# A change to a kernel

A Trainium2 kernel in raw Bass. Each change is traced through the code before it is run; then its result is given, and at the end why.

## The inputs

From the reference program:

~~~python
D_MODEL = 2048
BATCH = 1
SEQ = 256
DEPTH = 2
DEC_BATCH = 1
DEC_SEQ = 32
PAST_LEN = 512
CHUNK = 64
Q_BLOCK = 128
HEAD_DIM = 128
N_HEADS = D_MODEL // HEAD_DIM
H_A = N_HEADS // 2
KV_A = max(H_A // 4, 1)
H_B = N_HEADS - H_A
H_C = N_HEADS // 2
H_D = N_HEADS - H_C
IDX_HEADS = 8
IDX_DIM = 64
TOPK_MAX = 256
T5_BUCKETS = 32
T5_MAX_DIST = 128
D_LEFT_CHUNKS = 8
D_BAND_LEFT = D_LEFT_CHUNKS * CHUNK
D_REL_CLIP = 128
D_FF = 4 * D_MODEL
MIX_WIDTH = N_HEADS * HEAD_DIM
EVEN_SIZES = (H_A * HEAD_DIM, KV_A * HEAD_DIM, KV_A * HEAD_DIM, IDX_HEADS * IDX_DIM, IDX_DIM, IDX_HEADS,
              H_B * HEAD_DIM, H_B * HEAD_DIM, H_B * HEAD_DIM, H_B)
ODD_SIZES = (H_C * HEAD_DIM, H_C * HEAD_DIM, H_C * HEAD_DIM, H_D * HEAD_DIM, H_D * HEAD_DIM, H_D * HEAD_DIM)
EVEN_WIDTH = sum(EVEN_SIZES)
ODD_WIDTH = sum(ODD_SIZES)
N_EVEN = (DEPTH + 1) // 2
N_ODD = DEPTH // 2
EPS = 1e-6
NEG_INF = -1e30
F32 = jnp.float32
kernel_name = "hybrid_streaming_encoder_step"
~~~

The reference program's inputs, by name, type and shape:

~~~text
x_prompt: float32 [1, 256, 2048]
x_sample: float32 [1, 32, 2048]
cache_a_k: float32 [1, 1, 512, 2, 128]
cache_a_v: float32 [1, 1, 512, 2, 128]
cache_a_kidx: float32 [1, 1, 512, 64]
cache_b_k: float32 [1, 1, 512, 8, 128]
cache_b_v: float32 [1, 1, 512, 8, 128]
cache_b_logf: float32 [1, 1, 512, 8]
cache_c_k: float32 [1, 1, 512, 8, 128]
cache_c_v: float32 [1, 1, 512, 8, 128]
cache_d_k: float32 [1, 1, 512, 8, 128]
cache_d_v: float32 [1, 1, 512, 8, 128]
attn_norm: float32 [2, 2048]
mlp_norm: float32 [2, 2048]
w_in_even: float32 [1, 2048, 5200]
w_out_even: float32 [1, 2048, 2048]
w_in_odd: float32 [1, 2048, 6144]
w_out_odd: float32 [1, 2048, 2048]
a_q_norm: float32 [1, 128]
a_k_norm: float32 [1, 128]
b_q_norm: float32 [1, 128]
b_k_norm: float32 [1, 128]
forget_bias: float32 [1, 8]
t5_bias: float32 [32, 8]
d_q_norm: float32 [1, 128]
d_k_norm: float32 [1, 128]
d_rel_bias: float32 [1, 257, 8]
w_up: float32 [2, 2048, 8192]
w_down: float32 [2, 8192, 2048]
~~~

## The kernel

This version passes the check below. Parts that the changes do not touch are left out, as marked.

~~~python
from contextlib import ExitStack
import numpy as np
import concourse.bass as bass
from concourse import mybir
ALU = mybir.AluOpType
ACT = mybir.ActivationFunctionType
AX = mybir.AxisListType
F32 = mybir.dt.float32
F32R = mybir.dt.float32r
P = 128
D = 2048
KT = D // P
TP, TS = 256, 32
T = TP + TS
L = 512 + TS
PAST = 512
H = 8
# ... lines 18 to 24 left out
TOP_P, TOP_S = min(256, TP // 4), min(256, L // 4)
CHUNK = 64
SCALE = HD ** -0.5
REL0 = L - 1
REL = REL0 + TP
GF = 2
CK = 4
CH = KT // CK
CW = CK * GF * P
QUARTERS = 4
IN_A, SMALL_G, IN_B, OUT_G, QG = 8, 1, 12, 8, 16
G_INA = 0
G_SMALL = G_INA + IN_A
G_INB = G_SMALL + SMALL_G
G_OUT0 = G_INB + IN_B
G_MLP0 = G_OUT0 + OUT_G
G_INC = G_MLP0 + QUARTERS * QG
G_IND = G_INC + IN_B
G_OUT1 = G_IND + IN_B
G_MLP1 = G_OUT1 + OUT_G
NG = G_MLP1 + QUARTERS * QG
E_OUT0, E_OUT1 = OUT_G, 2 * OUT_G
HALF_CH = CH // 2
PH = {
    "A": dict(nkv=KV_A, f0=0),
    "B": dict(nkv=H, f0=8),
    "C": dict(nkv=H, f0=0),
    "D": dict(nkv=H, f0=8),
# ... lines 53 to 65 stand in the diff
W_TIES = W_PICK + ROUNDS_P
W_PICK_S = [5, 6, 7, 8, 9, 10, 11, 31, 32, 33, 34, 35, 36, 37, 37, 38, 38]
assert len(W_PICK_S) == ROUNDS_S
W_TIES_S = W_PICK_S[-1] + 1
W_SPREAD = W_TIES_S + 3
HALVES = ((0, TP), (TP, P))
WIDE = TP + P
def jobs_at(ph, w, late_p=0, late_s=None):
    late_s = late_p if late_s is None else late_s
    return [n for n in range(JOBS) if START[ph][n] == w - (late_p if n < H else late_s)]
def norm_pairs_at(ph, w):
    if ph == "C":
        return []
    if ph == "A":
        return [w - W_NORM_A] if W_NORM_A <= w < W_NORM_A + 5 else []
    return [4 + 2 * w, 5 + 2 * w] if w < 2 else []
def early_pair_at(ph, w):
    return [w - W_EARLY[ph]] if W_EARLY[ph] <= w < W_EARLY[ph] + 4 else []
def early_v_at(ph, w):
    i = w - W_EARLY[ph] - 4
    return [2 * i, 2 * i + 1] if 0 <= i < 4 else []
def v_heads_at(ph, w):
    if ph == "A":
        return [w - W_V_A] if W_V_A <= w < W_V_A + KV_A else []
    return list(range(4 * w, 4 * w + 4)) if ph == "C" and w < 2 else []
def build(nc, ins, outs):
    with ExitStack() as ctx:
# ... lines 93 to 95 left out
        def sem(name):
            if name not in sems:
                sems[name] = ctx.enter_context(nc.semaphore(name))
            return sems[name]
# ... lines 100 to 118 left out
        ident = sb("ident", [P, P])
        ones = sb("ones", [P, P])
        upto = sb("upto", [P, P])
        fold = sb("fold", [P, TS])
        rep = sb("rep", [TS, P])
# ... lines 124 to 135 left out
        neg_cum = sb("neg_cum", [H, TP + L])
# ... lines 137 to 141 left out
        ps = ctx.enter_context(nc.psum_tensor("ps", [P, 8, 512], F32))
# ... lines 143 to 148 left out
        def q_tiles(ph, h, n=1):
# ... lines 150 to 153 left out
        def pair_squares(ph, i):
            return sqs_dq[i % 2] if ph == "D" and i >= 4 else sqs[i % 2]
        def v_tile(ph, h):
            return proj[:, 10 + h, :] if ph == "A" else proj[:, 16 + h, :] if ph == "C" else v_bd[:, h, :]
# ... lines 158 to 163 left out
        pt = [scr[:, 640 * i:640 * i + 640] for i in range(2)]
# ... lines 165 to 168 left out
        probs = [tmp[:, 544 * i:544 * i + 544] for i in range(2)]
        addend = [acc[:, 544 * i:544 * i + 544] for i in range(2)]
        v_new, k_past, v_past = {}, {}, {}
        for ph in PH:
            n = PH[ph]["nkv"]
            m = 2 if ph == "A" else 4
            at, k_at, v_at = {"A": (1280, 2048, 3072), "B": (4096, 1280, 7168), "C": (1280, 4352, 6400),
                              "D": (4096, 1280, 7168)}[ph]
            v_new[ph] = scr[:, at:at + 3 * n * HD].rearrange("p (b h d) -> p b h d", b=3, h=n)
            k_past[ph] = s3(k_at, m, PAST)
            v_past[ph] = scr[:, v_at:v_at + m * PAST].rearrange("p (b h d) -> p b h d", b=4, h=m)
        mask_b, mask_bs = scr[:, 9216:9216 + WIDE], scr[:, 9728:9728 + L]
        mask_d = scr[:, 9216:9216 + WIDE]
        ik_p, ik_s = s3(4096, 2, TP), s3(4608, 2, L)
        relu = [scr[:, 5696 + 544 * i:5696 + 544 * i + 544] for i in range(2)]
        score, work = s3(6784, 2, TP), s3(7296, 2, TP)
        score_s, work_s, equal_s = scr[0:TS, 7808:8352], scr[0:TS, 8352:8896], scr[0:TS, 7168:7168 + L]
        sel, sel_s = s3(8896, 2, TP), scr[:, 9408:9408 + L]
# ... lines 187 to 207 left out
        hid_at = {"A": 0, "B": JOBS, "mlp0": 2 * JOBS, "C": 2 * JOBS + 32, "D": 3 * JOBS + 32, "mlp1": 4 * JOBS + 32}
        stored_at = {"A": 3 * 16, "B": 3 * 16, "C": 2 * 16, "D": 2 * 16}
# ... lines 210 to 222 left out
        def _(pe):
# ... lines 224 to 227 left out
            def out_pair(base, lead, half, j, window=None):
                e = base + lead + OUT_G * half + j
                pe.wait_ge(evacuated, e - 1)
                for i in range(HALF_CH):
                    c = base * CH + (OUT_G * half + j) * HALF_CH + i
                    pe.wait_ge(low_ready, c + 1)
                    for k2 in range(CK):
                        k = 8 * half + CK * i + k2
                        high, low = HID(k)
                        for f in range(GF):
# ... lines 238 to 241 left out
                            pe.matmul(out, wh, low, start=False, stop=False)
# ... lines 243 to 252 left out
            def group(n, odd, moving, tiles=GF, rows=P, ready=None, apart=False, lead=0, window=None):
                if not isinstance(n, int) or n >= 2:
                    pe.wait_ge(evacuated, n - 1 + lead)
                for kk in range(CH):
# ... lines 257 to 259 left out
                    for k2 in range(CK):
                        k = kk * CK + k2
                        high, low = moving(k)
                        for f in range(tiles):
# ... lines 264 to 269 left out
                            pe.matmul(out_low, wh, low, start=k == 0 and apart, stop=False)
# ... lines 271 to 317 left out
            def norm_sums(ph, i):
# ... lines 319 to 324 left out
                elif i < 4:
                    b = 4
                    pe.wait_ge(sem("A_s_read" if ph == "B" else "C_s_read"), H if ph == "B" else JOBS)
# ... lines 328 to 336 left out
            def turn_v(ph, h):
# ... lines 338 to 340 left out
                elif ph in "BD":
                    b = 6 + h % 2
                    if h == 0:
                        pe.wait_ge(hid_low_ready, hid_at["A"] + H if ph == "B" else hid_at["C"] + JOBS)
                    if h >= 2:
                        pe.wait_ge(sem(ph + "_v_copied"), h - 1)
                else:
                    b = 4 + h % 4
                    if h >= 4:
                        pe.wait_ge(sem(ph + "_v_copied"), h - 3)
                    if ph == "C" and h == 4:
                        pe.wait_ge(evacuated, G_INC + E_OUT0 + IN_B)
                v = v_tile(ph, h)
                pe.transpose(ps[:, b, 0:128], v[:, 0:128], ident[:, :])
                pe.transpose(ps[:, b, 128:256], v[:, 128:256], ident[:, :])
                pe.transpose(ps[0:TS, b, 256:384], v[:, 256:288], ident[:, :]).then_inc(sem(ph + "_v_turned"), 1)
            def prelude(ph, w):
                for h in v_heads_at(ph, w):
                    turn_v(ph, h)
                for i in norm_pairs_at(ph, w):
                    norm_sums(ph, i)
            def early(ph, w):
                for i in early_pair_at(ph, w):
                    norm_sums(ph, i)
                for h in early_v_at(ph, w):
# ... lines 366 to 375 stand in the diff
                    b = 4 + n % 2
                    q, k = q_tiles(ph, n)[:, 0, :], k_tile(ph, n // REP if ph == "A" else n)
                    for (at, keys), queries in zip(HALVES, (q[:, P:TP], q[:, 0:P])):
                        last = pe.matmul(ps[:, b, at:at + keys], queries, k[:, 0:keys], start=True, stop=ph != "B")
                        if ph == "B":
                            last = pe.matmul(ps[:, b, at:at + keys], ident[0:H, n:n + 1].to_broadcast([H, P]),
                                             neg_cum[:, 0:keys], start=False, stop=True)
# ... lines 383 to 388 stand in the diff
                    for j in range(4):
                        h = 4 * u + j
                        q = q_tiles(ph, h)[:, 0, TP:T]
                        kp, kn = (k_past[ph][:, u, :], u) if ph == "A" else (k_past[ph][:, j, :], h)
                        pairs_ = [(q, kp, k_tile(ph, kn)[:, TP:T])]
                        if ph == "B":
                            pairs_.append((ident[0:H, h:h + 1].to_broadcast([H, TS]), neg_cum[:, TP:TP + PAST],
                                           neg_cum[:, TP + PAST:TP + L]))
                        for m, (lhs, past, new) in enumerate(pairs_):
                            flags = dict(start=m == 0, stop=m == len(pairs_) - 1)
# ... lines 399 to 411 stand in the diff
                    pe.transpose(ps[:, 6, 128:256], p[:, 0:128], ident[:, :])
# ... lines 413 to 427 stand in the diff
                    v = v_new[ph][:, :, n // REP if ph == "A" else n, :]
                    pe.matmul(ps[:, 7, 0:TP], v[:, 0, :], w[:, 0:TP], start=True, stop=False)
                    last = pe.matmul(ps[:, 7, P:TP], v[:, 1, :], w[:, TP:TP + P], start=False, stop=True)
                else:
                    u = n - H
                    pe.wait_ge(sem(ph + "_v_past"), 16 * (u + 1) if ph != "A" else 16)
                    if ph == "A":
                        for b in range(4):
                            pe.matmul(ps[:, 7, 0:P], v_past[ph][:, b, u, :], w[:, b * P:b * P + P],
                                      start=b == 0, stop=False)
                        last = pe.matmul(ps[:, 7, 0:P], v_new[ph][0:TS, 2, u, :], w[0:TS, PAST:PAST + P],
                                         start=False, stop=True)
                    else:
                        for j in range(4):
                            out = ps[:, 7, TS * j:TS * j + TS]
                            for b in range(4):
                                pe.matmul(out, v_past[ph][:, b, j, :], w[:, b * P + TS * j:b * P + TS * j + TS],
                                          start=b == 0, stop=False)
                            last = pe.matmul(out, v_new[ph][0:TS, 2, 4 * u + j, :],
# ... lines 447 to 459 stand in the diff
                pe.wait_ge(evacuated, G_SMALL + 1)
                pe.transpose(ps[:, 6, 0:SMALL], small[:, 0:P], ident[0:SMALL, 0:SMALL])
                pe.transpose(ps[:, 6, SMALL:2 * SMALL], small[:, P:TP], ident[0:SMALL, 0:SMALL])
                pe.transpose(ps[0:TS, 6, 2 * SMALL:3 * SMALL], small[:, TP:T], ident[0:SMALL, 0:SMALL])
                for j in range(4):
                    last = pe.matmul(ps[32 * j:32 * j + 32, 6, 3 * SMALL:3 * SMALL + 2], small[:, TP:T],
                                     ident[0:SMALL, IDX_D + j:IDX_D + j + 5:4], start=True, stop=True)
                last.then_inc(sem("A_iw_turned"), 1)
            def dots(x):
                i, m = x // 4, x % 4
                pe.wait_ge(sem("A_relu"), max(2, x + 1))
                pe.matmul(ps[:, 4 + x % 2, :], proj[:, 12 + m, i * P:i * P + P],
                          ik_p.rearrange("p a b -> p (a b)"), start=True, stop=True).then_inc(sem("A_dots"), 1)
            def sample_dots(u):
                if u == 0:
                    pe.wait_ge(sem("A_ik_set"), 1)
                    pe.wait_ge(sem("A_ik_moved"), 64)
                else:
                    pe.wait_ge(sem("A_relu"), u)
                for j in range(4):
                    h = 4 * u + j
                    q = proj[:, 12 + h // 2, TP:T]
                    pe.matmul(flat[32 * j:32 * j + 32, 2048:2048 + PAST], q, ik_s[:, h % 2, 0:PAST],
                              start=True, stop=True)
                    last = pe.matmul(flat[32 * j:32 * j + 32, 2048 + PAST:2048 + L], q, ik_s[:, h % 2, PAST:L],
                                     start=True, stop=True)
                last.then_inc(sem("A_dots"), 1)
            def fold_quads():
                pe.wait_ge(sem("A_iw_copied"), 1)
                for u in range(2):
                    pe.wait_ge(sem("A_weighted"), u + 1)
                    pe.matmul(flat[0:TS, 3072:3072 + PAST], fold[:, :], relu[u][:, 0:PAST], start=u == 0, stop=u == 1)
                    last = pe.matmul(flat[0:TS, 3072 + PAST:3072 + L], fold[:, :], relu[u][:, PAST:L],
                                     start=u == 0, stop=u == 1)
                last.then_inc(sem("A_scores_s"), 1)
            def spread():
                pe.wait_ge(sem("A_chosen"), 1)
                pe.wait_ge(sem("A_pt_copied"), H)
                pe.wait_ge(hid_low_ready, hid_at["A"] + H)
                pe.wait_ge(sem("B_v_copied"), H)
                pe.matmul(flat[:, 3072:3072 + PAST], rep[:, :], score_s[:, 0:PAST], start=True, stop=True)
                pe.matmul(flat[:, 3072 + PAST:3072 + L], rep[:, :], score_s[:, PAST:L], start=True, stop=True)\
                  .then_inc(sem("A_spread"), 1)
            def window_a(w):
                attend("A", w)
                prelude("A", w)
                early("B", w)
# ... lines 507 to 518 left out
            def window_b(w):
                prelude("B", w)
                attend("B", w)
            def window_c(w):
                prelude("C", w)
                for n in jobs_at("C", w, 3, 4):
                    values("C", n)
                for n in jobs_at("C", w, 3):
                    if n >= H:
                        later_rest(n)
                for n in jobs_at("C", w, 2):
                    later(n)
                for n in jobs_at("C", w):
                    sticks(n)
                early("D", w)
            def window_d(w):
                prelude("D", w)
                attend("D", w)
            def forget():
# ... lines 538 to 546 left out
                for j in range(4):
                    out = ps[32 * j:32 * j + 32, 4, 2 * H:2 * H + 2]
                    for b in range(4):
                        pe.matmul(out, ones[:, 0:TS], lf_past[:, b, j:j + 5:4], start=b == 0, stop=False)
                    pe.matmul(out, upto[0:TS, 0:TS], lf[0:TS, 2, j:j + 5:4], start=False, stop=True)
# ... lines 552 to 560 left out
                out = ps[0:H, 7, 0:TS]
                for a in range(4):
                    pe.matmul(out, lf_past[:, a, :], ones[:, 0:TS], start=a == 0, stop=False)
                pe.matmul(out, lf[0:TS, 2, :], upto[0:TS, 0:TS], start=False, stop=True).then_inc(sem("B_cum"), 1)
            def sticks(n):
# ... lines 566 to 575 left out
                else:
# ... lines 577 to 579 left out
                    for j in range(4):
                        q = proj[:, 4 * u + j, TP:T]
                        for b in range(4):
                            at = 2048 + b * P + TS * j
                            pe.matmul(flat[:, at:at + TS], k_past["C"][:, j, b * P:b * P + P], q, start=True, stop=True)
                    pe.matmul(flat[:, 2560:2560 + P], proj[:, 8, 0:P], proj[:, 4 * u:4 * u + 4, TP:T],
                              start=True, stop=True)
                    for j in range(4):
                        at = 2560 + TS * j
                        last = pe.matmul(flat[0:TS, at:at + TS], proj[:, 8 + 4 * u + j, TP:T],
# ... lines 590 to 617 left out
            phase_beside(G_INB, 0, window_a, WINDOWS["A"])
            out_half(G_OUT0, 0, 0, hid_at["A"] + JOBS, window_b, WINDOWS["B"])
            out_half(G_OUT0, 0, 1, hid_at["B"] + JOBS)
            mlp(G_MLP0, "mlp0", E_OUT0, 1)
            pairs(G_INC, IN_B, X, x_tiles(2), lead=E_OUT0, window=sum_after(2, 1))
            phase_beside(G_IND, E_OUT0, window_c, WINDOWS["C"])
            out_half(G_OUT1, E_OUT0, 0, hid_at["C"] + JOBS, window_d, WINDOWS["D"])
            out_half(G_OUT1, E_OUT0, 1, hid_at["D"] + JOBS)
            mlp(G_MLP1, "mlp1", E_OUT1, 3)
        @block.scalar
        def _(act):
# ... lines 629 to 638 left out
            def gain_high(i, j, n=None):
# ... lines 640 to 642 left out
                for f in (0, 1):
                    last = act.activation(x_high[:, bass.ds(j * 2 + f, 1), :], resid[:, bass.ds(j * 2 + f, 1), :],
                                          ACT.Copy, scale=gains[:, i, bass.ds(j * 2 + f, 1)])
# ... lines 646 to 676 left out
            def rsqrt(ph, i):
                act.wait_ge(sem(ph + "_sums"), i + 1)
                if i >= 2:
                    act.wait_ge(sem(ph + "_normed"), i - 1)
                b = 6 if ph == "A" else 4 if i < 4 else 4 + 2 * (i % 2)
                act.activation(rss[i % 2], ps[:, b:b + 2, 0:T], ACT.Ln, bias=eps[:, :], scale=1.0 / HD)\
                   .then_inc(sem(ph + "_ln"), 1)
                act.wait_ge(sem(ph + "_ln"), i + 1)
                act.activation(rss[i % 2], rss[i % 2], ACT.Exp, scale=-0.5).then_inc(sem(ph + "_rsqrt"), 1)
            def copy_v(ph, h):
                act.wait_ge(sem(ph + "_v_turned"), h + 1)
                b = 4 + h % 4 if ph == "C" else 6 + h % 2
                act.activation(v_new[ph][:, 0:2, h, :], ps[:, b, 0:256].rearrange("p (b d) -> p b d", b=2), ACT.Copy)
                act.activation(v_new[ph][0:TS, 2, h, :], ps[0:TS, b, 256:384], ACT.Copy)\
                   .then_inc(sem(ph + "_v_copied"), 1)
            def prelude(ph, w):
                for h in v_heads_at(ph, w):
                    copy_v(ph, h)
                for i in norm_pairs_at(ph, w):
                    rsqrt(ph, i)
            def early(ph, w):
                for i in early_pair_at(ph, w):
                    rsqrt(ph, i)
                for h in early_v_at(ph, w):
                    copy_v(ph, h)
            def exps(ph, n):
                act.wait_ge(sem(ph + "_logits"), n + 1)
                p, r = probs[n % 2], n % 2
                if n < H:
                    act.activation(p[:, 0:TP], p[:, 0:TP], ACT.Exp, bias=nmax[:, r, 0:1], accum_out=total[:, r, 0:1])
                    act.activation(p[:, TP:WIDE], p[:, TP:WIDE], ACT.Exp, bias=nmax[:, r, 1:2],
                                   accum_out=total[:, r, 1:2]).then_inc(sem(ph + "_exps"), 1)
                else:
                    act.activation(p[:, 0:L], p[:, 0:L], ACT.Exp, bias=nmax[:, r, 0:1], accum_out=total[:, r, 0:1])\
                       .then_inc(sem(ph + "_exps"), 1)
            def pt_copy(ph, n):
# ... lines 713 to 727 stand in the diff
                act.wait_ge(sem(ph + "_mixed"), n + 1)
                f0 = PH[ph]["f0"]
                if n < H:
                    act.activation(hid(True, f0 + n)[:, 0, 0:TP], ps[:, 7, 0:TP], ACT.Copy).then_inc(hid_high_ready, 1)
                else:
                    f = f0 + 4 * (n - H)
                    act.activation(hid(True, f, 4)[:, :, TP:T], ps[:, 7, 0:P].rearrange("p (j t) -> p j t", j=4),
                                   ACT.Copy).then_inc(hid_high_ready, 1)
            def attend(ph, w):
# ... lines 737 to 745 stand in the diff
                if x >= 2:
                    act.wait_ge(sem("A_weighted_p"), x - 1)
                else:
                    act.wait_ge(sem("A_scores_s"), 1)
                act.activation(relu[x % 2][:, 0:512], ps[:, 4 + x % 2, :], ACT.Relu).then_inc(sem("A_relu"), 1)
            def sample_relu(u):
                act.wait_ge(sem("A_dots"), 1 + u)
                act.activation(relu[u][:, 0:L], flat[:, 2048:2048 + L], ACT.Relu).then_inc(sem("A_relu"), 1)
            def forget():
                act.wait_ge(sem("B_bf"), 1)
                act.activation(lf_t[:, :, :], lf[:, :, :], ACT.Abs).then_inc(sem("B_lf_act"), 1)
                act.wait_ge(sem("B_lf_act"), 1)
                act.activation(lf_t[:, :, :], lf_t[:, :, :], ACT.Exp, scale=-1.0).then_inc(sem("B_lf_act"), 1)
                act.wait_ge(sem("B_lf_act"), 2)
                act.activation(lf_t[:, :, :], lf_t[:, :, :], ACT.Ln, bias=one[:, :]).then_inc(sem("B_lf_act"), 1)
            def before(ph):
                def run(w):
                    for n in jobs_at(ph, w, 1):
                        exps(ph, n)
                return run
            def window_a(w):
                prelude("A", w)
                if W_DOTS <= w < W_DOTS + 8:
# ... lines 769 to 774 left out
                early("B", w)
            def window_b(w):
                prelude("B", w)
                attend("B", w)
            def window_d(w):
                prelude("D", w)
                attend("D", w)
# ... lines 782 to 793 left out
            def weights_c(w):
                for n in jobs_at("C", w, 3, 4):
# ... lines 796 to 798 left out
            def window_c(w):
                prelude("C", w)
                for n in jobs_at("C", w, 3, 4):
                    mixed_high("C", n)
                for n in jobs_at("C", w):
                    softplus_part(n)
                early("D", w)
# ... lines 806 to 811 left out
            act.dma_start(ident[:, :], ins["c_ident"]).then_inc(consts, 16)
# ... lines 813 to 835 left out
            chunks_beside(G_INB, IN_WINDOWS, before("A"), window_a, WINDOWS["A"])
            chunks_beside(G_OUT0, OUT_WINDOWS, before("B"), window_b, WINDOWS["B"])
# ... lines 838 to 851 left out
            chunks_beside(G_IND, IN_WINDOWS, weights_c, window_c, WINDOWS["C"])
            chunks_beside(G_OUT1, OUT_WINDOWS, before("D"), window_d, WINDOWS["D"])
# ... lines 854 to 859 left out
        def _(dve):
# ... lines 861 to 865 left out
            def low(n, kk):
                dve.wait_ge(high_ready, n * CH + kk + 1)
                if not isinstance(n, int) or n * CH + kk >= 2:
                    dve.wait_ge(chunk_used, n * CH + (kk - 1))
                dve.tensor_tensor(w_low[:, kk % 2, :], raw[:, kk, :], w_high[:, kk % 2, :].bitcast(F32), ALU.subtract)\
                   .then_inc(low_ready, 1)
            def before(n, last=False, i_norm=None):
                low(n, 2)
                low(n, 3)
                if i_norm is not None:
                    norm(i_norm)
                if not last:
                    low(n + 1, 0)
                dve.wait_ge(chunk_used, (n + 1) * CH)
            rb = rinv[:, :].unsqueeze(1).to_broadcast([P, 2, T])
            def evac_in(n, odd, at, i_norm=None):
                before(n, i_norm=i_norm)
                dve.tensor_tensor(proj[:, bass.ds(at, 2), :], ps[:, 2 * odd:2 * odd + 2, 0:T], rb, ALU.mult)\
                   .then_inc(evacuated, 1)
                low(n + 1, 1)
            def evac_apart(n, odd, out, rows=P, first=False):
                if first:
                    low(1, 0)
                    dve.wait_ge(chunk_used, CH)
                    low(1, 1)
                    norm(0)
                else:
                    before(n)
                    low(n + 1, 1)
                tiles = out.shape[1]
                both = tmp2[0:rows, 0:tiles, :]
                dve.wait_ge(low_sums, n + 1)
                dve.tensor_tensor(both, ps[0:rows, 2 * odd:2 * odd + tiles, 0:T], both, ALU.add).then_inc(summed, 1)
                dve.wait_ge(summed, n + 1)
                dve.tensor_tensor(out, both, rinv[0:rows, :].unsqueeze(1).to_broadcast([rows, tiles, T]), ALU.mult)\
                   .then_inc(evacuated, 1)
            def evac_up(n, lead, odd, j, t, i_norm=None):
# ... lines 903 to 911 stand in the diff
                                  ALU.subtract).then_inc(hid_low_ready, 1)
            def HH(t):
                return t + HH_BASE[0]
            HH_BASE = [0]
            def evac_add(n, odd, j, last=False):
                before(n, last)
                r = resid[:, bass.ds(j * 2, 2), :]
                dve.tensor_tensor(r, r, ps[:, 2 * odd:2 * odd + 2, 0:T], ALU.add).then_inc(evacuated, 1)
                if not last:
                    low(n + 1, 1)
            def gain_low(i, j, x_at):
                dve.wait_ge(x_high_ready, x_at)
                for f in (0, 1):
                    last = dve.scalar_tensor_tensor(
                        x_low[:, bass.ds(j * 2 + f, 1), :], resid[:, bass.ds(j * 2 + f, 1), :],
                        gains[:, i, bass.ds(j * 2 + f, 1)], x_high[:, bass.ds(j * 2 + f, 1), :].bitcast(F32),
                        ALU.mult, ALU.subtract)
                last.then_inc(x_low_ready, 1)
            def norm(i):
                dve.wait_ge(ss_ready, i + 1)
                dve.tensor_scalar(mean_sq, ps[:, 6 if i == 0 else 4, 0:T], 1.0 / D, EPS, ALU.mult, ALU.add).then_inc(mean_ready, 1)
                dve.wait_ge(mean_ready, i + 1)
                dve.wait_ge(rinv_ready, i + 1)
# ... lines 935 to 943 left out
            def phase_beside(base, prev, window, windows):
                first, second = window
                for w in range(max(IN_WINDOWS, windows)):
                    first(w)
                    if w < IN_WINDOWS:
# ... lines 949 to 959 left out
                        low(c // CH, c % CH)
                    second(w)
            def out_chunk(base, lead, half, w):
# ... lines 963 to 969 left out
                low((c + 2) // CH, (c + 2) % CH)
            def out_beside(base, lead, window, windows):
                first, second = window
                for w in range(max(OUT_WINDOWS, windows)):
                    first(w)
                    if w < OUT_WINDOWS:
                        out_chunk(base, lead, 0, w)
                    second(w)
            def last_half(base, lead, i_norm):
                for j in range(OUT_G):
                    for i in range(HALF_CH):
                        out_chunk(base, lead, 1, HALF_CH * j + i)
                    dve.wait_ge(evacuated, base + lead + OUT_G + j + 1)
                    gain_low(i_norm, j, 8 * i_norm + j + 1)
            def prelude(ph, w, early=False):
                for i in (early_pair_at if early else norm_pairs_at)(ph, w):
                    if early and i == 0:
                        dve.wait_ge(evacuated, G_INB + 8 if ph == "B" else G_IND + E_OUT0 + 8)
                    dve.wait_ge(sem(ph + "_rsqrt"), i + 1)
                    g = {"A": 0, "B": 2, "D": 4}[ph] + (i >= 4 if ph == "A" else i < 4)
                    pair = norm_pair(ph, i)
                    dve.scalar_tensor_tensor(pair, pair, qk_gain[:, g:g + 1], rss[i % 2], ALU.mult, ALU.mult)\
                       .then_inc(sem(ph + "_normed"), 1)
            def logits(ph, n):
                dve.wait_ge(sem(ph + "_scored"), n + 1)
# ... lines 995 to 1000 stand in the diff
                    if n < H:
                        for i, (at, keys) in enumerate(HALVES):
                            last = dve.scalar_tensor_tensor(
                                p[:, at:at + keys], ps[:, 4 + n % 2, at:at + keys], cum_q[:, 1 - i, n:n + 1],
                                mask_b[:, at:at + keys], ALU.add, ALU.add)
                    else:
                        last = dve.scalar_tensor_tensor(p[:, 0:L], flat[:, 2048:2048 + L],
                                                        cum_qs[:, n - H:n - H + 1], mask_bs, ALU.add, ALU.add)
                else:
                    if ph == "A" or n < H:
                        dve.wait_ge(sem(ph + "_addend"), n + 1)
                    else:
                        dve.wait_ge(sem(f"{ph}_bias{n % 2}"), 16 * (n // 2 + 1))
                    if n < H:
                        last = dve.tensor_tensor(p[:, 0:WIDE], ps[:, 4 + n % 2, 0:WIDE], addend[n % 2][:, 0:WIDE], ALU.add)
                    else:
                        last = dve.tensor_tensor(p[:, 0:L], flat[:, 2048:2048 + L], addend[n % 2][:, 0:L], ALU.add)
                last.then_inc(sem(ph + "_s_read"), 1)
                dve.wait_ge(sem(ph + "_s_read"), n + 1)
                if n < H:
                    for i, (at, keys) in enumerate(HALVES):
                        last = dve.tensor_reduce(nmax[:, r, i:i + 1], p[:, at:at + keys], AX.X, ALU.max, negate=True)
                    last.then_inc(sem(ph + "_logits"), 1)
                else:
                    dve.tensor_reduce(nmax[:, r, 0:1], p[:, 0:L], AX.X, ALU.max, negate=True)\
                       .then_inc(sem(ph + "_logits"), 1)
            def normalize(ph, n):
                dve.wait_ge(sem(ph + "_exps"), n + 1)
                p, r = probs[n % 2], n % 2
                m = 2 if n < H else 1
                link(dve.reciprocal(inv[:, r, 0:m], total[:, r, 0:m]))
                if n < H:
                    dve.tensor_scalar(p[:, 0:TP], p[:, 0:TP], inv[:, r, 0:1], None, ALU.mult)
                    dve.tensor_scalar(p[:, TP:WIDE], p[:, TP:WIDE], inv[:, r, 1:2], None, ALU.mult)\
                       .then_inc(sem(ph + "_probs"), 1)
                else:
                    dve.tensor_scalar(p[:, 0:L], p[:, 0:L], inv[:, r, 0:1], None, ALU.mult)\
                       .then_inc(sem(ph + "_probs"), 1)
            def mixed_low(ph, n):
                dve.wait_ge(hid_high_ready, hid_at[ph] + n + 1)
                f0 = PH[ph]["f0"]
                if n < H:
                    dve.tensor_tensor(hid(False, f0 + n)[:, 0, 0:TP], ps[:, 7, 0:TP],
                                      hid(True, f0 + n)[:, 0, 0:TP].bitcast(F32),
                                      ALU.subtract).then_inc(hid_low_ready, 1)
                else:
                    f = f0 + 4 * (n - H)
                    dve.tensor_tensor(hid(False, f, 4)[:, :, TP:T], ps[:, 7, 0:P].rearrange("p (j t) -> p j t", j=4),
                                      hid(True, f, 4)[:, :, TP:T].bitcast(F32), ALU.subtract).then_inc(hid_low_ready, 1)
# ... lines 1050 to 1056 stand in the diff
                    for n in jobs_at(ph, w, 1):
                        normalize(ph, n)
                return run
            def pick_round(c, score_ap, work_ap, rows, r, rounds):
                t8 = top8[0:rows, c, :]
                link(dve.max(t8, score_ap if r == 0 else work_ap))
                if r < rounds - 1:
                    link(dve.match_replace(work_ap, t8, score_ap if r == 0 else work_ap, -3e38))
            def pick_ties(c, score_ap, work_ap, sel_ap, eq_ap, rows, keep, out01, step):
                last, missing = top8[0:rows, c, 7:8], need[0:rows, c:c + 1]
                if step == 0:
                    link(dve.tensor_scalar(sel_ap, score_ap, last, None, ALU.is_gt, ALU.add, accum_out=missing))
                    link(dve.tensor_scalar(missing, missing, -1.0, float(keep), ALU.mult, ALU.add))
                    link(dve.tensor_scalar(eq_ap, score_ap, last, None, ALU.is_equal))
                if step == 1:
                    link(dve.tensor_tensor_scan(work_ap, eq_ap, eq_ap, 0.0, ALU.add, ALU.max))
                if step == 2:
                    link(dve.scalar_tensor_tensor(eq_ap, work_ap, missing, eq_ap, ALU.is_le, ALU.mult))
                    return dve.tensor_tensor(out01, sel_ap, eq_ap, ALU.add)
            def weigh_dots(x):
                i, m = x // 4, x % 4
                if x == 0:
                    dve.wait_ge(sem("A_chunk_mask"), 16)
                dve.wait_ge(sem("A_relu"), 3 + x)
# ... lines 1081 to 1090 left out
            def weigh_sample(u):
                dve.wait_ge(sem("A_relu"), 1 + u)
                dve.tensor_scalar(relu[u][:, 0:L], relu[u][:, 0:L], iw_s[:, u:u + 1], None, ALU.mult)\
                   .then_inc(sem("A_weighted"), 1)
            def copy_iw():
                dve.wait_ge(sem("A_iw_turned"), 1)
                dve.tensor_copy(iwbf[:, 0:2, :], ps[:, 6, 0:2 * SMALL].rearrange("p (i c) -> p i c", i=2)[:, :, IDX_D:SMALL])
                dve.tensor_copy(iwbf[0:TS, 2, :], ps[0:TS, 6, 2 * SMALL + IDX_D:3 * SMALL])
# ... lines 1099 to 1109 left out
            def copy_cum():
# ... lines 1111 to 1114 left out
                dve.tensor_scalar(neg_cum[:, TP:TP + L], flat[0:H, 3072:3072 + L], -1.0, None, ALU.mult)\
                   .then_inc(sem("B_cum_copied"), 1)
                dve.wait_ge(sem("B_cum_copied"), 1)
            def window_a(w):
# ... lines 1119 to 1123 left out
                if w == W_FOLD:
                    dve.wait_ge(sem("A_scores_s"), 1)
                    dve.tensor_copy(score_s, flat[0:TS, 3072:3072 + L]).then_inc(sem("A_score_copied"), 1)
# ... lines 1127 to 1136 left out
                prelude("B", w, early=True)
# ... lines 1138 to 1149 left out
                for r in range(ROUNDS_S):
                    if W_PICK_S[r] == w:
                        pick_round(2, score_s, work_s, TS, r, ROUNDS_S)
                if W_TIES_S <= w < W_TIES_S + 3:
                    ins_ = pick_ties(2, score_s, work_s, sel_s[0:TS, :], equal_s, TS, TOP_S, score_s,
# ... lines 1155 to 1157 left out
                if w == W_SPREAD:
                    dve.wait_ge(sem("A_spread"), 1)
                    dve.tensor_scalar(sel_s, flat[:, 3072:3072 + L], -1.0, -NEG, ALU.add, ALU.mult)\
                       .then_inc(sem("A_sel_s"), 1)
            def window_b(w):
                prelude("B", w)
                attend("B", w)
            def window_d(w):
                prelude("D", w)
                attend("D", w)
            def keeps(n):
# ... lines 1169 to 1178 left out
                else:
                    dve.tensor_scalar(k[:, 0:PAST], y[:, 0:PAST], -1.0, None, ALU.mult)
                    dve.tensor_tensor(k[:, PAST:640].rearrange("p (j t) -> p j t", j=4),
                                      y[:, PAST:640].rearrange("p (j t) -> p j t", j=4),
                                      mask_cn.unsqueeze(1).to_broadcast([P, 4, TS]), ALU.mult)\
# ... lines 1184 to 1186 left out
            def log_weights(n):
# ... lines 1188 to 1193 left out
                else:
                    dve.wait_ge(sem("C_later"), H + 2 * (n - H) + 1)
                    dve.tensor_tensor(x[:, PAST:640], y[:, PAST:640], ps[:, 6, 0:P], ALU.add)\
                       .then_inc(sem("C_later_read"), 1)
            def log_weights_rest(n):
                x, y = xs[n % 2], ys[n % 2]
                dve.wait_ge(sem("C_later"), H + 2 * (n - H) + 2)
                dve.tensor_tensor(x[:, 0:PAST], y[:, 0:PAST], ps[:, 6, :], ALU.add).then_inc(sem("C_later_read"), 1)
            def clear_weights(w):
                for n in jobs_at("C", w, 3, 4):
# ... lines 1204 to 1208 left out
                    else:
                        xn = x[:, PAST:640].rearrange("p (j t) -> p j t", j=4)
                        dve.scalar_tensor_tensor(xn, xn, -1.0, mask_cn.unsqueeze(1).to_broadcast([P, 4, TS]),
                                                 ALU.mult, ALU.mult).then_inc(sem("C_weighted"), 1)
            def window_c(w):
                if w == 0:
                    scale_q()
                for n in jobs_at("C", w, 3, 4):
                    mixed_low("C", n)
                for n in jobs_at("C", w, 3):
                    if n >= H:
                        log_weights_rest(n)
                for n in jobs_at("C", w, 2):
                    log_weights(n)
                for n in jobs_at("C", w):
# ... lines 1224 to 1226 left out
                prelude("D", w, early=True)
# ... lines 1228 to 1235 left out
            for kk, j0, j1 in START_ORDER:
                low(0, kk)
# ... lines 1238 to 1258 left out
            dve.tensor_copy(ik_s[0:IDX_D, 0, PAST:L], small[0:IDX_D, TP:T]).then_inc(sem("A_ik_set"), 1)
# ... lines 1260 to 1262 left out
            phase_beside(G_INB, "A", (before_chunk("A"), window_a), WINDOWS["A"])
            dve.wait_ge(evacuated, G_INB + IN_B)
            out_beside(G_OUT0, 0, (before_chunk("B"), window_b), WINDOWS["B"])
# ... lines 1266 to 1282 left out
            phase_beside(G_IND, "C", (clear_weights, window_c), WINDOWS["C"])
            dve.wait_ge(evacuated, G_IND + E_OUT0 + IN_B)
            out_beside(G_OUT1, E_OUT0, (before_chunk("D"), window_d), WINDOWS["D"])
# ... lines 1286 to 1292 left out
        def _(pool):
# ... lines 1294 to 1315 left out
            def squares(ph, first, end):
                for i in range(first, end):
                    if ph in "BD" and i % 2 == 0:
                        lead = 0 if ph == "B" else E_OUT0
                        pool.wait_ge(evacuated, (G_INB if ph == "B" else G_IND) + lead + 4 + i + 2)
# ... lines 1321 to 1328 left out
            def bias(ph, n):
                if n >= 2:
                    pool.wait_ge(sem(ph + "_s_read"), n - 1)
                a, rows = (addend[n % 2][:, 0:WIDE], ins["bias_" + ph][n]) if n < H else \
                    (addend[n % 2][:, 0:L], ins[f"bias_{ph}_s"][n - H])
                pool.dma_start(a, rows).then_inc(sem(f"{ph}_bias{n % 2}"), 16)
            def masked(ph, n):
                pool.wait_ge(sem(f"{ph}_bias{n % 2}"), 16 * (n // 2 + 1))
                a = addend[n % 2][:, 0:WIDE] if n < H else addend[n % 2][:, 0:L]
# ... lines 1338 to 1365 left out
            pool.dma_start(ik_s[0:IDX_D, 0, 0:PAST], ins["ik_past"]).then_inc(sem("A_ik_moved"), 16)
            pool.dma_start(ik_s[IDX_D:P, 1, 0:PAST], ins["ik_past"]).then_inc(sem("A_ik_moved"), 16)
            pool.dma_start(sel, ins["mask_d"].rearrange("p (i s) -> p i s", i=2)).then_inc(sem("A_chunk_mask"), 16)
            pool.dma_start(k_past["A"], ins["k_past_A"]).then_inc(sem("A_k_past"), 16)
            pool.dma_start(v_past["A"], ins["v_past_A"]).then_inc(sem("A_v_past"), 16)
            pool.wait_ge(sem("A_ik_set"), 1)
            pool.dma_start(ik_p[IDX_D:P, 1, :], small[0:IDX_D, 0:TP]).then_inc(sem("A_ik_moved"), 16)
            pool.dma_start(ik_s[IDX_D:P, 1, PAST:L], small[0:IDX_D, TP:T]).then_inc(sem("A_ik_moved"), 16)
            squares("A", 0, 5)
            pool.wait_ge(sem("A_normed"), 5)
# ... lines 1376 to 1384 left out
            squares("B", 0, 4)
# ... lines 1386 to 1392 left out
            squares("B", 4, 6)
            pool.wait_ge(hid_low_ready, hid_at["B"])
            load_quad("B", 0)
            load_quad_v("B", 0)
            squares("B", 6, 8)
            second_quad("B")
# ... lines 1399 to 1403 left out
            load_quad("C", 0)
            load_quad_v("C", 0)
# ... lines 1406 to 1410 left out
            second_quad("C")
            pool.wait_ge(hid_low_ready, hid_at["D"])
            pool.dma_start(mask_d, ins["mask_d"][:, 0:WIDE]).then_inc(sem("D_mask"), 16)
            load_quad("D", 0)
            load_quad_v("D", 0)
            squares("D", 0, 4)
            pool.wait_ge(sem("D_normed"), 4)
            store("d_k", k_bd[:, :, :], "D_stored")
            squares("D", 4, 8)
            pool.wait_ge(sem("D_mask"), 16)
            addends("D", 0, JOBS)
            second_quad("D")
# ... lines 1423 to 1429 left out
def kernel(**inputs):
# ... lines 1431 to 1434 left out
    a = {k: _np.asarray(v) for k, v in inputs.items()}
# ... lines 1436 to 1446 left out
    narrow = _np.zeros((D, GF * P), f32)
    narrow[:, 0:SMALL] = _np.concatenate([ik, iw, bf], 1)
    def mlp(i):
        up, down = a["w_up"][i], a["w_down"][i]
        parts = []
        for q in range(QUARTERS):
            parts += [groups(up[:, q * D:(q + 1) * D]), groups(down[q * D:(q + 1) * D])]
# ... lines 1454 to 1460 left out
    s, t = _np.arange(L)[:, None], _np.arange(L)[None, :]
# ... lines 1462 to 1467 left out
    mask_cn = _np.zeros((P, TS), f32)
    mask_cn[0:TS] = strict[0:TS, 0:TS]
# ... lines 1470 to 1474 left out
    j_t = _np.arange(P) % TS
    fold = (j_t[:, None] == _np.arange(TS)[None, :]).astype(f32)
    def quads_k(c):
        return c.transpose(1, 2, 0).reshape(2, -1, HD, PAST).transpose(0, 2, 1, 3)
# ... lines 1479 to 1481 left out
    arrays = {
# ... lines 1483 to 1490 left out
        "k_past_A": ka.transpose(1, 0, 2, 3).reshape(HD, 2, PAST),
# ... lines 1492 to 1498 left out
        "mask_bs": causal[PAST + j_t],
# ... lines 1500 to 1503 left out
    for ph, rows in (("A", a["t5_bias"][bucket].T), ("D", a["d_rel_bias"][0][clip].T)):
        arrays["bias_" + ph] = rows[:, REL0 + s.T[:, 0:TP] - t.T[0:TP]].reshape(H, 2, P, TP)[:, ::-1]\
            .transpose(0, 2, 1, 3).reshape(H, P, 2 * TP)[:, :, 0:WIDE]
        arrays[f"bias_{ph}_s"] = rows[:, REL0 + s.T - t.T[PAST:L]].reshape(2, P, L)
    for ph in "BCD":
        arrays["k_past_" + ph] = quads_k(a[f"cache_{ph.lower()}_k"][0, 0])
        arrays["v_past_" + ph] = quads_v(a[f"cache_{ph.lower()}_v"][0, 0])
    arrays = {k: _np.ascontiguousarray(v) for k, v in arrays.items()}
# ... lines 1512 to 1514 left out
    ins = {k: nc.dram_tensor("in_" + k, v.shape, _mybir.dt.from_np(v.dtype), kind="ExternalInput").ap() for k, v in arrays.items()}
    outs = {k: nc.dram_tensor("out_" + k, v, _mybir.dt.float32, kind="ExternalOutput").ap() for k, v in shapes.items()}
    build(nc, ins, outs)
    res = _run(nc, [{"in_" + k: v for k, v in arrays.items()}], core_ids=[0]).results[0]
    y = res["out_y"].transpose(2, 1, 0).reshape(T, D)
# ... lines 1520 to 1528 left out
~~~

## The check

Each version is built for the chip and then run in the instruction-level simulator with its race detector on. The run must end, and the outputs must be finite and agree with the reference within bounds. A version can fail by a data race, a semaphore race, a deadlock, NaN or inf, wrong values, a read of memory that it has not written, or a refusal by the build. The simulator fills memory that was never written with NaN and refuses most reads of bytes that still belong to an earlier tile. The race detector takes semaphore waits and drains, with what follows from them, as order. Queue order serves between TensorE's matmuls and transposes, except in the row-tile case below; on another engine it does not order a compute instruction's write after an earlier compute instruction's read, whatever the distance. It also counts as data races, when nothing orders them, two engines on one PSUM bank and 32-partition quadrant, reads included; two matmuls from different row tiles of one tiling mode into one bank and quadrant; and two Pool instructions in which different Q7 cores both read or both write the same 16 partitions, the cores being counted from each operand's start partition. A wait on an engine's compute instruction covers its earlier compute instructions. Most reads of SBUF or PSUM bytes last written under another tensor's name are refused, padding included.

## Change 1, to the kernel above

~~~diff
--- before.py
+++ after.py
@@ -53,13 +53,13 @@
 }
 JOBS = H + 2
 START = {
-    "A": [23 + n for n in range(H)] + [43, 46],
-    "B": [2 + n for n in range(H)] + [10, 12],
+    "A": [23 + n for n in range(H)] + [43, 45],
+    "B": [1 + n for n in range(H)] + [9, 11],
     "C": [1 + 3 * n for n in range(H)] + [25, 29],
-    "D": [2 + n for n in range(H)] + [10, 12],
+    "D": [1 + n for n in range(H)] + [9, 11],
 }
 W_EARLY = {"B": 33, "D": 34}
-WINDOWS = {ph: s[-1] + (5 if ph == "C" else 4) for ph, s in START.items()}
+WINDOWS = {ph: s[-1] + (5 if ph == "C" else 3) for ph, s in START.items()}
 IN_WINDOWS, OUT_WINDOWS = IN_B * CH, OUT_G * HALF_CH
 W_DOTS_S, W_FOLD, W_DOTS, W_NORM_A, W_V_A, W_PICK, W_LF = 2, 4, 4, 5, 10, 12, 13
 ROUNDS_P, ROUNDS_S = TOP_P // 8, TOP_S // 8
@@ -366,10 +366,15 @@
                     turn_v(ph, h)
             def scores(ph, n):
                 c = PH[ph]
-                if n == 0:
-                    pe.wait_ge(sem(ph + "_normed"), (8 + c["nkv"]) // 2)
-                    if ph == "A":
-                        pe.wait_ge(sem("B_cum_copied"), 1)
+                if n == 0 and ph == "A":
+                    pe.wait_ge(sem("A_normed"), (8 + c["nkv"]) // 2)
+                    pe.wait_ge(sem("B_cum_copied"), 1)
+                if ph in "BD" and n < H:
+                    pe.wait_ge(sem(ph + "_normed"), 4 + n // 2 + 1)
+                    if n == 0:
+                        pe.wait_ge(sem(ph + "_ln"), 7)
+                    if n == 1:
+                        pe.wait_ge(sem(ph + "_ln"), 8)
                 if n < H:
                     if n >= 2:
                         pe.wait_ge(sem(ph + "_s_read"), n - 1)
@@ -383,6 +388,8 @@
                 else:
                     u = n - H
                     pe.wait_ge(sem(ph + "_s_read"), n)
+                    if u:
+                        pe.wait_ge(sem(ph + "_pt_copied"), n)
                     if ph == "A" and n == H:
                         pe.wait_ge(sem("B_rsqrt"), 4)
                     pe.wait_ge(sem(ph + "_k_past"), 16 * (u + 1) if ph != "A" else 16)
@@ -399,13 +406,10 @@
                             pe.matmul(flat[32 * j:32 * j + 32, 2048:2048 + PAST], lhs, past, **flags)
                             last = pe.matmul(flat[32 * j:32 * j + 32, 2048 + PAST:2048 + L], lhs, new, **flags)
                 last.then_inc(sem(ph + "_scored"), 1)
-            def turn_rest(ph, n):
-                pe.wait_ge(sem(ph + "_pt_copied"), H + 2 * (n - H) + 1)
-                pe.transpose(ps[0:TS, 6, 0:P], probs[n % 2][:, PAST:L], ident[:, :]).then_inc(sem(ph + "_turned"), 1)
             def turn(ph, n):
                 pe.wait_ge(sem(ph + "_probs"), n + 1)
                 if n >= 1:
-                    pe.wait_ge(sem(ph + "_pt_copied"), n if n <= H else n + (n - H))
+                    pe.wait_ge(sem(ph + "_pt_copied"), n)
                 p = probs[n % 2]
                 if n < H:
                     pe.transpose(ps[:, 6, 0:128], p[:, 256:384], ident[:, :])
@@ -413,15 +417,15 @@
                     pe.transpose(ps[:, 6, 256:384], p[:, 128:256], ident[:, :]).then_inc(sem(ph + "_turned"), 1)
                 else:
                     for b in range(4):
-                        last = pe.transpose(ps[:, 6, b * P:b * P + P], p[:, b * P:b * P + P], ident[:, :])
-                    last.then_inc(sem(ph + "_turned"), 1)
+                        pe.transpose(ps[:, 6, b * P:b * P + P], p[:, b * P:b * P + P], ident[:, :])
+                    pe.transpose(ps[0:TS, 5, 384:512], p[:, PAST:L], ident[:, :]).then_inc(sem(ph + "_turned"), 1)
             def values(ph, n):
                 c = PH[ph]
                 w = xs[n % 2] if ph == "C" else pt[n % 2]
                 if ph == "C":
                     pe.wait_ge(sem("C_weighted"), n + 1)
                 else:
-                    pe.wait_ge(sem(ph + "_pt_copied"), n + 1 if n < H else H + 2 * (n - H + 1))
+                    pe.wait_ge(sem(ph + "_pt_copied"), n + 1)
                 if n >= 1:
                     pe.wait_ge(hid_low_ready, hid_at[ph] + n)
                 if n < H:
@@ -447,13 +451,10 @@
                                              w[0:TS, PAST + TS * j:PAST + TS * j + TS], start=False, stop=True)
                 last.then_inc(sem(ph + "_mixed"), 1)
             def attend(ph, w):
-                for n in jobs_at(ph, w, 2, 3):
+                for n in jobs_at(ph, w, 2):
                     values(ph, n)
                 for n in jobs_at(ph, w, 1):
                     turn(ph, n)
-                for n in jobs_at(ph, w, 2):
-                    if n >= H:
-                        turn_rest(ph, n)
                 for n in jobs_at(ph, w):
                     scores(ph, n)
             def turn_iw():
@@ -713,15 +714,12 @@
                 w = pt[n % 2]
                 if n >= 2:
                     act.wait_ge(sem(ph + "_mixed"), n - 1)
+                act.wait_ge(sem(ph + "_turned"), n + 1)
                 if n < H:
-                    act.wait_ge(sem(ph + "_turned"), n + 1)
                     act.activation(w[:, 0:384], ps[:, 6, 0:384], ACT.Copy).then_inc(sem(ph + "_pt_copied"), 1)
                 else:
-                    act.wait_ge(sem(ph + "_turned"), H + 2 * (n - H) + 1)
-                    act.activation(w[:, 0:512], ps[:, 6, 0:512], ACT.Copy).then_inc(sem(ph + "_pt_copied"), 1)
-            def pt_copy_rest(ph, n):
-                act.wait_ge(sem(ph + "_turned"), H + 2 * (n - H) + 2)
-                act.activation(pt[n % 2][0:TS, 512:640], ps[0:TS, 6, 0:P], ACT.Copy).then_inc(sem(ph + "_pt_copied"), 1)
+                    act.activation(w[:, 0:512], ps[:, 6, 0:512], ACT.Copy)
+                    act.activation(w[0:TS, 512:640], ps[0:TS, 5, 384:512], ACT.Copy).then_inc(sem(ph + "_pt_copied"), 1)
             def mixed_high(ph, n):
                 if n == 0 and ph in "BD":
                     act.wait_ge(sem(ph + "_stored"), stored_at[ph])
@@ -737,9 +735,6 @@
                 for n in jobs_at(ph, w, 1):
                     pt_copy(ph, n)
                 for n in jobs_at(ph, w, 2):
-                    if n >= H:
-                        pt_copy_rest(ph, n)
-                for n in jobs_at(ph, w, 2, 3):
                     mixed_high(ph, n)
             def dots_relu(x):
                 act.wait_ge(sem("A_dots"), 3 + x)
@@ -903,9 +898,9 @@
                 before(n, i_norm=i_norm)
                 dve.scalar_tensor_tensor(tmp2, ps[:, 2 * odd:2 * odd + 2, 0:T], 0.0, rb, ALU.max, ALU.mult)\
                    .then_inc(evacuated, 1)
-                low(n + 1, 1)
                 dve.wait_ge(evacuated, n + lead + 1)
                 dve.tensor_tensor(tmp2, tmp2, tmp2, ALU.mult).then_inc(squared, 1)
+                low(n + 1, 1)
                 dve.wait_ge(squared, t + 1)
                 dve.wait_ge(hid_high_ready, HH(t) + 1)
                 dve.tensor_tensor(hid(False, 2 * j, 2), tmp2, hid(True, 2 * j, 2).bitcast(F32),
@@ -995,6 +990,8 @@
                 if n >= 2:
                     dve.wait_ge(sem(ph + "_turned"), n - 1)
                 p, r = probs[n % 2], n % 2
+                if n < 2 and ph in "BD":
+                    dve.wait_ge(sem(ph + "_normed"), 7 + n)
                 if ph == "B":
                     if n == 0:
                         dve.wait_ge(sem("B_masks"), 32)
@@ -1050,7 +1047,7 @@
             def attend(ph, w):
                 for n in jobs_at(ph, w):
                     logits(ph, n)
-                for n in jobs_at(ph, w, 2, 3):
+                for n in jobs_at(ph, w, 2):
                     mixed_low(ph, n)
             def before_chunk(ph):
                 def run(w):
~~~

### Trace

1. The hunks in order.
- `START`: A's last job 46→45; B and D prompt jobs at windows 1..8, sample jobs at 9 and 11. `WINDOWS` for A, B, D become 48, 14, 14.
- PE `scores`: the single `_normed` wait at n=0 stays for A only; B and D get `_normed` ≥ 4+n//2+1 and `_ln` ≥ 7 (n=0), 8 (n=1). Banks 4, 5.
- PE `scores`, sample: `_pt_copied` ≥ n when u=1.
- `turn_rest` removed; `turn` waits `_pt_copied` ≥ n.
- `turn`, sample: fifth transpose into `ps[0:TS, 5, 384:512]`; `values` waits `_pt_copied` ≥ n+1.
- PE `attend`: `values` at lag 2 for all jobs.
- ACT `pt_copy`: one `_turned` wait, a second copy out of bank 5; `pt_copy_rest` removed; `mixed_high` at lag 2.
- DVE `evac_up`: `low(n + 1, 1)` moves after the squaring.
- DVE `logits`: `_normed` ≥ 7+n for n<2 in B, D.
- DVE `attend`: `mixed_low` at lag 2.

2. Counts. `_turned`, `_pt_copied` and `_mixed` now rise once per job, n+1 after job n, ten in all. `turn(n)` waits `_probs` n+1 and `_pt_copied` n; `pt_copy(n)` waits `_turned` n+1 and `_mixed` n-1; `values(n)` waits `_pt_copied` n+1; `logits(n)` waits `_turned` n-1. For n=9: 10, 9; 10, 8; 10; 8. All are reachable, and `logits(9)` over `probs[1]` needs `turn(7)`, which is count 8. Waits on these counts in the left-out Pool lines (`second_quad`) cannot be checked. The last lag-2 step falls at 45+2=47 < 48 and 11+2=13 < 14, so every job completes.

3. Bank 5 in the sample turn. `flat[:, 2048:2048 + L]` covers 544 columns: bank 4 and bank 5 columns 0:32, all quadrants.
- Does the transpose meet the DVE read of job n's scores? It follows `_probs` n+1, which follows `_exps`, `_logits` and the wait `_s_read` n+1. All reads of prompt job 7 (bank 5) precede that on DVE and are covered.
- Does the ACT copy of job 8 meet `scores(9)`? The new `pe.wait_ge(sem(ph + "_pt_copied"), n)` needs 9, posted by that very copy.
- Does the transpose of job 9 meet the copy of job 8? `turn` waits `_pt_copied` 9.
- ACT's copy against DVE: `logits(9)` comes after `_scored` 10, itself after `_pt_copied` 9.
- The two PE writers of bank 5 both use 128 rows (`q` over HD, `p[:, PAST:L]` over P); phase B's `ident[0:H, ...]` matmul is a row tile at 0, and it completes before `_scored`, which precedes the transpose.
- The transpose clears written bits in bank 5, quadrant 0, but no group is open there.
The operand is fp32, 32 partitions by 128 columns, inside one bank, and written before it is read.

4. After job 9's copy, who writes bank 5 next? Phase A windows: jobs 8, 9 at 43, 45; turns at 44, 46; values at 45, 47. `early("B", w)` runs norm pairs at 33..36 and `turn_v` at 37..40 into banks 6, 7, all earlier. In `window_b`, `norm_sums("B", 4)` uses b = 4 + 2·(4%2) = 4, banks 4 and 5, at window 0 of B. On PE it stands after `values("A", 9)`, which waited `A_pt_copied` 10, so the copy is done. For D after C and the MLP after B the same `values(9)` wait precedes. `spread` at `W_SPREAD` = 42 waits `A_pt_copied` 8; only prompt copies exist by then, as jobs 0..7 turn at 24..31.

5. The norm banks in B and D. `norm_pairs_at` gives [4,5] at w=0 and [6,7] at w=1; `rsqrt` reads banks b:b+2 with b = 4, 6, 4, 6 for i = 4..7. At w=1 PE runs `prelude` (sums 6, 7), then `scores(0)` into bank 4. The last reader of banks 4, 5 is the Ln of i=6, count 7: `_ln` ≥ 7 matches. `scores(1)` at w=2 writes bank 5; `_ln` ≥ 8 covers it. At w=2 `turn(0)` writes bank 6, last read by Ln 7: `_probs` 1 comes from `exps(0)` on ACT, issued in `before(2)` after `rsqrt(7)` in window 1, and a wait on that instruction covers the earlier one. `values(0)` into bank 7 at w=3 stands behind the same chain. `logits(0)` reads bank 4, which does not clash with ACT's reads of banks 6, 7.

6. Normalised operands. The old wait was `_normed` (8+8)//2 = 8. The gain index `g + (i < 4)` and the store of `d_k` after `D_normed` 4 mark pairs 0..3 as keys and 4..7 as queries. Head n lies in pair 4+n//2, count 4+n//2+1: n=0 needs 5, n=7 needs 8. Sample jobs follow `scores(7)`, which waited 8. `q_tiles` and `norm_pair` are left out.

7. The new wait in `logits`. `probs` lies in `tmp`; the wait 7+n suggests `rss` or the squares share it (definitions left out). `logits(0)` writes `probs[0]` after `_normed` 7, the read of `rss[0]` for i=6; `logits(1)` after 8. `rss[1]` for i=7 is written by ACT after `_normed` 6 and read by DVE in `prelude(1)`, before `logits(0)` in queue order but with no wait on it. If `probs[0]`, 544 columns, ends before `rss[1]` (a pair is 2·288 = 576), nothing overlaps; the printed lines do not give the offsets.

8. Deadlock at w=1. DVE `window_b(1)` issues `prelude` (6, 7) before `logits(0)`, so the wait for 7 is on its own earlier work. That needs `_rsqrt` 7, 8 from ACT's `prelude(1)`, which needs `_sums` 8 from PE's `prelude(1)`, ahead of `scores(0)`. Pool's `squares("B", 6, 8)` follows `hid_low_ready` ≥ 10, reached at the end of A. For D, `logits(0)` needs `D_addend` 1 from `addends("D", 0, JOBS)`, issued after `squares("D", 4, 8)`, which needs nothing from w=1. At window 11 `scores(9)` waits `_pt_copied` 9 from ACT's window 10, and `values(8)` already waited for that value in the same window. ACT issues `pt_copy` before `mixed_high`; PE issues `values` before `turn`; `mixed_high(n)` needs only `values(n)`, whose copy came a window earlier. `values(9)` waits `hid_low_ready` for job 8, posted two windows before. No cycle appears.

9. `evac_up`. The squaring follows the wait on `evacuated`, and `low(n + 1, 1)` now posts one instruction later. Its own waits (`high_ready`, `chunk_used`) do not depend on the `squared` count that this squaring posts. It touches `w_low` and `raw`, not `tmp2`.

10. Weighing. No printed line shows an unordered pair or an unreachable count. The riskiest new access is the transpose into `ps[0:TS, 5, 384:512]` with ACT's copy out of it while bank 5 also holds sample scores; `pe.wait_ge(sem(ph + "_pt_copied"), n)` in `scores` closes it. The remaining doubt is the unseen placement of `rss` against `probs` and the unseen Pool waits. The forecast is a pass.

Verdict before the run: it passes the check (chance of passing: 70 in 100).

### Result

The version passed the check. It also gave the right result on a Trainium2 chip.

## Why change 1 passed

A near version failed with a data race:

~~~text
PsumBankConflict: PSUM bank conflict (core 0): Activation READ(ps) and the earlier PE WRITE(ps) both use PSUM bank 5, partitions 0-31, and nothing orders them: the earlier instruction is PE instruction #2097 and engine Activation is only synchronized with PE instructions through #2095.
Prior Instruction I-2414 :  PE Matmult out=[dt.float32@ps_set+2560:[[4096, 32], [1, 32]]] in=[dt.float32@proj_set+2848:[[6912, 128], [1, 32]], dt.float32@proj_set+1408:[[6912, 128], [1, 32]]] start_tensor_calc=True stop_tensor_calc=True tile_size=(128, 32) tile_position=(0, 0) 
[cut]
~~~

From that version to this one:

~~~diff
--- before.py
+++ after.py
@@ -54,5 +54,5 @@
 JOBS = H + 2
 START = {
-    "A": [23 + n for n in range(H)] + [43, 44],
+    "A": [23 + n for n in range(H)] + [43, 45],
     "B": [1 + n for n in range(H)] + [9, 11],
     "C": [1 + 3 * n for n in range(H)] + [25, 29],
@@ -389,4 +389,6 @@
                     u = n - H
                     pe.wait_ge(sem(ph + "_s_read"), n)
+                    if u:
+                        pe.wait_ge(sem(ph + "_pt_copied"), n)
                     if ph == "A" and n == H:
                         pe.wait_ge(sem("B_rsqrt"), 4)
@@ -989,4 +991,6 @@
                     dve.wait_ge(sem(ph + "_turned"), n - 1)
                 p, r = probs[n % 2], n % 2
+                if n < 2 and ph in "BD":
+                    dve.wait_ge(sem(ph + "_normed"), 7 + n)
                 if ph == "B":
                     if n == 0:
~~~

The exposed place is PSUM bank 5, which the change gives a second use: `turn` transposes the sample tail into `ps[0:TS, 5, 384:512]` and `pt_copy` reads it on ScalarE, while sample `scores` writes `flat[32 * j:32 * j + 32, 2048 + PAST:2048 + L]`, bank 5 columns 0:32. The columns are disjoint, but the Trainium skill ("PSUM — Partial Sum Buffer") states that two engines on one bank and 32-partition quadrant collide even at different addresses; the check counts the same.

The near version's message names this kind of pair: an Activation read of bank 5, partitions 0-31, against matmul I-2414, output `ps_set+2560` (2048 + 512), 32 partitions by 32 columns, the j=0 write of new-key scores. Its operands, `proj_set+1408` (4·288 + 256) and `proj_set+2848` (9·288 + 256), are the sample columns of `proj` tiles 4 and 9, so the writer is `scores("A", 9)`. The reader, synchronized through #2095, two TensorE instructions before the write, is job 8's copy. There `scores(9)` waited only `_s_read` ≥ 9, a VectorE count, and `_k_past`, a DMA count; neither says anything of ScalarE's copy. With A's sample jobs at 43 and 44, `turn("A", 8)`, `scores("A", 9)` and the copy all fall in window 44.

Here `pe.wait_ge(sem(ph + "_pt_copied"), n)` holds `scores(9)` until count 9, which job 8's bank-5 copy posts. Moving the job to 45 puts `values("A", 8)`, which waits the same 9, ahead of it on TensorE. In B and D, windows 9 and 11 give that order already. Either line alone: not run.

The trace in hindsight. Step 3 decided it, naming the wait `_pt_copied` 9 between job 8's bank-5 copy and `scores(9)`; step 8 saw that `values(8)` waits the same count in that window for B and D.

Step 4 is false in saying that the same `values(9)` wait precedes D after C: `values("C", n)` waits `C_weighted`, not `_pt_copied`, and C has no `turn` or `pt_copy`. Step 8 is false in saying that `mixed_high(n)` needs only `values(n)`: at n = 0 in B and D it also waits `_stored`. Neither slip touches the bank-5 order.

Steps 2 (`second_quad`), 6 (`norm_pair`, `q_tiles`) and 7 (`rss` against `probs`) rested on left-out lines, steps 6 and 7 on inference. The run settles these doubts: no race or deadlock was reported, and the chip gave the right result.

To carry over. When a change parks a result in unused columns of a PSUM bank that another stage writes, list every access to that bank and quadrant, reads included, and find what orders each one before or after the new write and the new read wherever the engines differ; disjoint columns give no protection.
